# Scalar-engine order in the first mixer's prologue: the gates' Exp and Ln against the copies of the turned vectors and spatial weights

A Trainium2 kernel in raw Bass, reviewed for correctness before it was run.

## The reference

~~~python
import jax, jax.numpy as jnp
from jax import lax
import numpy as np
import math
D_MODEL = 1024
BATCH = 1
SEQ = 256
DEPTH = 2
N_EVEN = (DEPTH + 1) // 2
N_ODD = DEPTH // 2
A_WIDTH = D_MODEL // 2
A_HEADS = 4
A_HEAD_DIM = A_WIDTH // A_HEADS
MLSTM_CHUNK = 128
CONV_WIDTH = 5
B_WIDTH = D_MODEL - A_WIDTH
B_GROUPS = 4
B_GROUP_DIM = B_WIDTH // B_GROUPS
SGU_CHUNK = 128
AB_IN = 4 * A_WIDTH + 4 * A_HEADS + 2 * B_WIDTH
C_HEADS = 16
C_NOPE = 64
C_ROPE = 32
C_V = 64
Q_LORA = 384
KV_LORA = 256
C_IN = Q_LORA + KV_LORA + C_ROPE
ROPE_BASE = 10000.0
Q_BLOCK = 128
D_FF = 4 * D_MODEL
EPS = 1e-6
def rms_norm(x, g):
    xf = x.astype(jnp.float32)
    y = xf * lax.rsqrt(jnp.mean(xf * xf, axis=-1, keepdims=True) + EPS)
    return (y * g.astype(jnp.float32)).astype(x.dtype)
def centred_dwconv(x, w):
    pad = (w.shape[0] - 1) // 2
    return lax.conv_general_dilated(
        x, w[:, None, :].astype(x.dtype), window_strides=(1,),
        padding=[(pad, pad)], dimension_numbers=("NWC", "WIO", "NWC"),
        feature_group_count=x.shape[-1])
def mlstm_scan(q, k, v, log_i, log_f):
    bsz, nh, seq, dh = q.shape
    L = MLSTM_CHUNK
    nc = seq // L
    def to_chunks(t):
        return jnp.moveaxis(t.reshape(bsz, nh, nc, L, *t.shape[3:]), 2, 0)
    lower = jnp.tril(jnp.ones((L, L), dtype=bool))
    def step(carry, xs):
        C, n, m = carry
        qc, kc, vc, li, lf = xs
        b = jnp.cumsum(lf, axis=-1)
        dmat = jnp.where(lower, b[..., :, None] - b[..., None, :] + li[..., None, :], -jnp.inf)
        m_t = jnp.maximum(b + m[..., None], jnp.max(dmat, axis=-1))
        inter = jnp.exp(b + m[..., None] - m_t)
        s = jnp.einsum("bhtd,bhsd->bhts", qc, kc) * jnp.exp(dmat - m_t[..., None])
        num = (jnp.einsum("bhts,bhse->bhte", s, vc)
               + inter[..., None] * jnp.einsum("bhtd,bhde->bhte", qc, C))
        den = jnp.sum(s, axis=-1) + inter * jnp.einsum("bhtd,bhd->bht", qc, n)
        h = num / jnp.maximum(jnp.abs(den), jnp.exp(-m_t))[..., None]
        g = b[..., -1]
        w_log = g[..., None] - b + li
        m_new = jnp.maximum(g + m, jnp.max(w_log, axis=-1))
        decay = jnp.exp(g + m - m_new)
        w = jnp.exp(w_log - m_new[..., None])
        C_new = decay[..., None, None] * C + jnp.einsum("bhs,bhsd,bhse->bhde", w, kc, vc)
        n_new = decay[..., None] * n + jnp.einsum("bhs,bhsd->bhd", w, kc)
        return (C_new, n_new, m_new), h
    init = (jnp.zeros((bsz, nh, dh, dh), jnp.float32),
            jnp.zeros((bsz, nh, dh), jnp.float32),
            jnp.zeros((bsz, nh), jnp.float32))
    _, h = lax.scan(step, init, (to_chunks(q), to_chunks(k), to_chunks(v),
                                 to_chunks(log_i), to_chunks(log_f)))
    return jnp.moveaxis(h, 0, 2).reshape(bsz, nh, seq, dh)
def ab_mixer(h, w_in, conv_w, gate_b, head_g, v_g, ws, bs, w_out):
    bsz, seq, _ = h.shape
    p = h @ w_in
    qk, va, oa, gates, uv = jnp.split(
        p, [2 * A_WIDTH, 3 * A_WIDTH, 4 * A_WIDTH, 4 * A_WIDTH + 4 * A_HEADS], axis=-1)
    qk = jax.nn.silu(centred_dwconv(qk, conv_w))
    def heads(t):
        return t.reshape(bsz, seq, A_HEADS, A_HEAD_DIM).transpose(0, 2, 1, 3).astype(jnp.float32)
    q = heads(qk[..., :A_WIDTH]) * (A_HEAD_DIM ** -0.5)
    k = heads(qk[..., A_WIDTH:])
    v = heads(va)
    g = (gates + gate_b).astype(jnp.float32).reshape(bsz, seq, 4, A_HEADS).transpose(2, 0, 3, 1)
    li_f, lf_f = g[0], jax.nn.log_sigmoid(g[1])
    li_b, lf_b = g[2], jax.nn.log_sigmoid(g[3])
    h_fwd = mlstm_scan(q, k, v, li_f, lf_f)
    fl = lambda t: jnp.flip(t, axis=2)
    h_bwd = fl(mlstm_scan(fl(q), fl(k), fl(v), jnp.flip(li_b, -1), jnp.flip(lf_b, -1)))
    ha = rms_norm(h_fwd + h_bwd, head_g.reshape(A_HEADS, 1, A_HEAD_DIM))
    ha = ha.transpose(0, 2, 1, 3).reshape(bsz, seq, A_WIDTH).astype(h.dtype) * jax.nn.sigmoid(oa)
    u, vb = jnp.split(jax.nn.gelu(uv), 2, axis=-1)
    vb = rms_norm(vb.reshape(bsz, seq, B_GROUPS, B_GROUP_DIM), v_g.reshape(B_GROUPS, B_GROUP_DIM))
    vb = vb.reshape(bsz, seq // SGU_CHUNK, SGU_CHUNK, B_GROUPS, B_GROUP_DIM)
    sp = jnp.einsum("gts,bnsgc->bntgc", ws, vb) + bs.T[:, :, None]
    hb = u * sp.reshape(bsz, seq, B_WIDTH)
    return jnp.concatenate([ha, hb], axis=-1) @ w_out
def apply_rope(x, cos, sin):
    half = x.shape[-1] // 2
    x1, x2 = x[..., :half], x[..., half:]
    return jnp.concatenate([x1 * cos - x2 * sin, x1 * sin + x2 * cos], axis=-1).astype(x.dtype)
def mla_mixer(h, positions, w_in, q_g, kv_g, w_uq, w_ukv, w_out):
    bsz, seq, _ = h.shape
    cq, ckv, kr = jnp.split(h @ w_in, [Q_LORA, Q_LORA + KV_LORA], axis=-1)
    q = (rms_norm(cq, q_g) @ w_uq).reshape(bsz, seq, C_HEADS, C_NOPE + C_ROPE)
    kv = (rms_norm(ckv, kv_g) @ w_ukv).reshape(bsz, seq, C_HEADS, C_NOPE + C_V)
    half = C_ROPE // 2
    freq = ROPE_BASE ** (-jnp.arange(half, dtype=jnp.float32) / half)
    ang = positions.astype(jnp.float32)[..., None] * freq
    cos = jnp.cos(ang)[:, :, None, :]
    sin = jnp.sin(ang)[:, :, None, :]
    q_rope = apply_rope(q[..., C_NOPE:], cos, sin)
    k_rope = apply_rope(kr[:, :, None, :], cos, sin)
    qf = jnp.concatenate([q[..., :C_NOPE], q_rope], axis=-1)
    kf = jnp.concatenate([kv[..., :C_NOPE],
                          jnp.broadcast_to(k_rope, (bsz, seq, C_HEADS, C_ROPE))], axis=-1)
    v = kv[..., C_NOPE:]
    scale = (C_NOPE + C_ROPE) ** -0.5
    qb = jnp.moveaxis(qf.reshape(bsz, seq // Q_BLOCK, Q_BLOCK, C_HEADS, C_NOPE + C_ROPE), 1, 0)
    def attend(qblk):
        s = jnp.einsum("bqhd,bkhd->bhqk", qblk, kf, preferred_element_type=jnp.float32) * scale
        pr = jax.nn.softmax(s, axis=-1)
        return jnp.einsum("bhqk,bkhd->bqhd", pr.astype(v.dtype), v)
    o = lax.map(attend, qb)
    o = jnp.moveaxis(o, 0, 1).reshape(bsz, seq, C_HEADS * C_V)
    return o @ w_out
def first_inputs(seed: int = 0) -> dict:
    key = jax.random.key(seed)
    ks = iter(jax.random.split(key, 40))
    f32 = jnp.float32
    def nrm(shape, scale):
        return jax.random.normal(next(ks), shape, f32) * scale
    def gain(shape):
        return 1.0 + 0.02 * jax.random.normal(next(ks), shape, f32)
    x = jax.random.normal(next(ks), (BATCH, SEQ, D_MODEL), f32)
    offsets = jax.random.randint(next(ks), (BATCH, 1), 0, 1024, dtype=jnp.int32)
    positions = offsets + jnp.arange(SEQ, dtype=jnp.int32)[None, :]
    forget_b = jnp.linspace(3.0, 6.0, A_HEADS, dtype=f32)
    gate_b = jnp.concatenate([
        nrm((N_EVEN, A_HEADS), 0.1),
        forget_b + nrm((N_EVEN, A_HEADS), 0.1),
        nrm((N_EVEN, A_HEADS), 0.1),
        forget_b + nrm((N_EVEN, A_HEADS), 0.1)], axis=-1)
    return {
        "x": x,
        "positions": positions,
        "ab_norm": gain((N_EVEN, D_MODEL)),
        "ab_w_in": nrm((N_EVEN, D_MODEL, AB_IN), D_MODEL ** -0.5),
        "ab_conv": nrm((N_EVEN, CONV_WIDTH, 2 * A_WIDTH), CONV_WIDTH ** -0.5),
        "ab_gate_b": gate_b,
        "ab_head_g": gain((N_EVEN, A_WIDTH)),
        "ab_v_g": gain((N_EVEN, B_WIDTH)),
        "ab_ws": nrm((N_EVEN, B_GROUPS, SGU_CHUNK, SGU_CHUNK), SGU_CHUNK ** -0.5),
        "ab_bs": gain((N_EVEN, B_GROUPS, SGU_CHUNK)),
        "ab_w_out": nrm((N_EVEN, A_WIDTH + B_WIDTH, D_MODEL), (A_WIDTH + B_WIDTH) ** -0.5),
        "c_norm": gain((N_ODD, D_MODEL)),
        "c_w_in": nrm((N_ODD, D_MODEL, C_IN), D_MODEL ** -0.5),
        "c_q_g": gain((N_ODD, Q_LORA)),
        "c_kv_g": gain((N_ODD, KV_LORA)),
        "c_w_uq": nrm((N_ODD, Q_LORA, C_HEADS * (C_NOPE + C_ROPE)), Q_LORA ** -0.5),
        "c_w_ukv": nrm((N_ODD, KV_LORA, C_HEADS * (C_NOPE + C_V)), KV_LORA ** -0.5),
        "c_w_out": nrm((N_ODD, C_HEADS * C_V, D_MODEL), (C_HEADS * C_V) ** -0.5),
        "ffn_norm": gain((DEPTH, D_MODEL)),
        "ffn_w1": nrm((DEPTH, D_MODEL, D_FF), D_MODEL ** -0.5),
        "ffn_w2": nrm((DEPTH, D_FF, D_MODEL), D_FF ** -0.5),
        "final_norm": gain((D_MODEL,)),
    }
def first_block(x, positions, ab_norm, ab_w_in, ab_conv, ab_gate_b, ab_head_g, ab_v_g,
              ab_ws, ab_bs, ab_w_out, c_norm, c_w_in, c_q_g, c_kv_g, c_w_uq, c_w_ukv,
              c_w_out, ffn_norm, ffn_w1, ffn_w2, final_norm):
    for layer in range(DEPTH):
        j = layer // 2
        if layer % 2 == 0:
            x = x + ab_mixer(rms_norm(x, ab_norm[j]), ab_w_in[j], ab_conv[j], ab_gate_b[j],
                             ab_head_g[j], ab_v_g[j], ab_ws[j], ab_bs[j], ab_w_out[j])
        else:
            x = x + mla_mixer(rms_norm(x, c_norm[j]), positions, c_w_in[j], c_q_g[j],
                              c_kv_g[j], c_w_uq[j], c_w_ukv[j], c_w_out[j])
        hf = rms_norm(x, ffn_norm[layer])
        x = x + jnp.square(jax.nn.relu(hf @ ffn_w1[layer])) @ ffn_w2[layer]
    return rms_norm(x, final_norm)
DEPTH_2 = 1
N_HEADS = 16
HEAD_DIM = D_MODEL // N_HEADS
N_MIXERS = 2
CHUNK = 64
LEFT_CHUNKS = 8
BAND = (LEFT_CHUNKS + 1) * CHUNK
REL_CLIP = 128
N_REL = (CHUNK - 1) + REL_CLIP + 1
D_FF_2 = int(math.ceil(D_MODEL * 8 / 3 / 256) * 256)
N_A_LAYERS = (DEPTH_2 + N_MIXERS - 1) // N_MIXERS
RMS_EPS = 1e-6
def rms_norm_2(x, g):
    xf = x.astype(jnp.float32)
    y = xf * lax.rsqrt(jnp.mean(xf * xf, axis=-1, keepdims=True) + RMS_EPS)
    return (y * g.astype(jnp.float32)).astype(x.dtype)
def split_heads(h, w_qkv):
    b, s, _ = h.shape
    qkv = (h @ w_qkv).reshape(b, s, 3, N_HEADS, HEAD_DIM)
    qkv = jnp.transpose(qkv, (2, 0, 3, 1, 4))
    return qkv[0], qkv[1], qkv[2]
def merge_heads(o):
    b, h, s, d = o.shape
    return jnp.transpose(o, (0, 2, 1, 3)).reshape(b, s, h * d)
def chunk_relpos_attention(h, w_qkv, w_o, rel_bias):
    b, s, _ = h.shape
    n_chunks = s // CHUNK
    q, k, v = split_heads(h, w_qkv)
    i_idx = np.arange(CHUNK)[:, None]
    j_idx = np.arange(BAND)[None, :]
    rel = np.clip(LEFT_CHUNKS * CHUNK + i_idx - j_idx, -(CHUNK - 1), REL_CLIP) + (CHUNK - 1)
    bias = jnp.take(rel_bias, jnp.asarray(rel, dtype=jnp.int32), axis=1).astype(jnp.float32)
    scale = 1.0 / math.sqrt(HEAD_DIM)
    outs = []
    for c in range(n_chunks):
        k0 = max(0, (c - LEFT_CHUNKS) * CHUNK)
        k1 = (c + 1) * CHUNK
        n_keys = k1 - k0
        q_blk = q[:, :, c * CHUNK:(c + 1) * CHUNK]
        sc = jnp.einsum('bhqd,bhkd->bhqk', q_blk, k[:, :, k0:k1]).astype(jnp.float32) * scale
        sc = sc + bias[None, :, :, BAND - n_keys:]
        p = jax.nn.softmax(sc, axis=-1).astype(v.dtype)
        outs.append(jnp.einsum('bhqk,bhkd->bhqd', p, v[:, :, k0:k1]))
    o = jnp.concatenate(outs, axis=2)
    return merge_heads(o) @ w_o
def stick_breaking_attention(h, w_qkv, w_o):
    b, s, _ = h.shape
    q, k, v = split_heads(h, w_qkv)
    scale = 1.0 / math.sqrt(HEAD_DIM)
    outs = []
    for qb in range(s // Q_BLOCK):
        n_keys = (qb + 1) * Q_BLOCK
        q_blk = q[:, :, qb * Q_BLOCK:(qb + 1) * Q_BLOCK]
        z = jnp.einsum('bhqd,bhkd->bhqk', q_blk, k[:, :, :n_keys]).astype(jnp.float32) * scale
        t_pos = qb * Q_BLOCK + np.arange(Q_BLOCK)
        causal = jnp.asarray((np.arange(n_keys)[None, :] < t_pos[:, None])[None, None])
        log_keep = jnp.where(causal, jax.nn.log_sigmoid(-z), 0.0)
        suffix = lax.cumsum(log_keep, axis=3, reverse=True) - log_keep
        a = jnp.where(causal, jnp.exp(jax.nn.log_sigmoid(z) + suffix), 0.0).astype(v.dtype)
        outs.append(jnp.einsum('bhqk,bhkd->bhqd', a, v[:, :, :n_keys]))
    o = jnp.concatenate(outs, axis=2)
    return merge_heads(o) @ w_o
def swiglu(h, w_gate, w_up, w_down):
    return (jax.nn.silu(h @ w_gate) * (h @ w_up)) @ w_down
def second_inputs(seed: int = 0) -> dict:
    key = jax.random.key(seed)
    ks = jax.random.split(key, 12)
    d, f = D_MODEL, D_FF_2
    nrm = lambda k, shape, fan: jax.random.normal(k, shape, jnp.float32) * (fan ** -0.5)
    gain = lambda k: 1.0 + 0.02 * jax.random.normal(k, (DEPTH_2, d), jnp.float32)
    return {
        "x": jax.random.normal(ks[0], (BATCH, SEQ, d), jnp.float32),
        "g_pre_mix": gain(ks[1]),
        "g_post_mix": gain(ks[2]),
        "w_qkv": nrm(ks[3], (DEPTH_2, d, 3 * d), d),
        "w_o": nrm(ks[4], (DEPTH_2, d, d), d),
        "rel_bias": 0.5 * jax.random.normal(ks[5], (N_A_LAYERS, N_HEADS, N_REL), jnp.float32),
        "g_pre_ffn": gain(ks[6]),
        "g_post_ffn": gain(ks[7]),
        "w_gate": nrm(ks[8], (DEPTH_2, d, f), d),
        "w_up": nrm(ks[9], (DEPTH_2, d, f), d),
        "w_down": nrm(ks[10], (DEPTH_2, f, d), f),
    }
def second_block(x, g_pre_mix, g_post_mix, w_qkv, w_o, rel_bias, g_pre_ffn, g_post_ffn, w_gate, w_up, w_down):
    for i in range(DEPTH_2):
        h = rms_norm_2(x, g_pre_mix[i])
        if i % N_MIXERS == 0:
            m = chunk_relpos_attention(h, w_qkv[i], w_o[i], rel_bias[i // N_MIXERS])
        else:
            m = stick_breaking_attention(h, w_qkv[i], w_o[i])
        x = x + rms_norm_2(m, g_post_mix[i])
        h = rms_norm_2(x, g_pre_ffn[i])
        x = x + rms_norm_2(swiglu(h, w_gate[i], w_up[i], w_down[i]), g_post_ffn[i])
    return x
def setup_inputs(seed=0):
    out = dict(first_inputs(seed))
    for name, value in second_inputs(seed + 1).items():
        if name != "x":
            out[name + "_2"] = value
    return out
def reference(
    x, positions, ab_norm, ab_w_in, ab_conv, ab_gate_b, ab_head_g, ab_v_g, ab_ws, ab_bs,
    ab_w_out, c_norm, c_w_in, c_q_g, c_kv_g, c_w_uq, c_w_ukv, c_w_out, ffn_norm, ffn_w1, ffn_w2,
    final_norm, g_pre_mix_2, g_post_mix_2, w_qkv_2, w_o_2, rel_bias_2, g_pre_ffn_2,
    g_post_ffn_2, w_gate_2, w_up_2, w_down_2,
):
    x = first_block(
        x, positions, ab_norm, ab_w_in, ab_conv, ab_gate_b, ab_head_g, ab_v_g, ab_ws, ab_bs,
        ab_w_out, c_norm, c_w_in, c_q_g, c_kv_g, c_w_uq, c_w_ukv, c_w_out, ffn_norm, ffn_w1,
        ffn_w2, final_norm,
    )
    return second_block(
        x, g_pre_mix_2, g_post_mix_2, w_qkv_2, w_o_2, rel_bias_2, g_pre_ffn_2, g_post_ffn_2,
        w_gate_2, w_up_2, w_down_2,
    )
_drawn_inputs = setup_inputs
def setup_inputs(seed=0):
    import zlib
    import numpy as np
    out = dict(_drawn_inputs(seed))
    spreads = {}
    factors = {'ab_norm': 2.903,
     'ab_head_g': 7.141,
     'ab_v_g': 7.022,
     'ab_bs': 7.614,
     'c_norm': 8.0,
     'c_q_g': 8.0,
     'c_kv_g': 8.0,
     'g_pre_mix_2': 3.263,
     'g_post_mix_2': 3.514,
     'g_pre_ffn_2': 3.67,
     'g_post_ffn_2': 4.847}
    for name, (base, spread) in spreads.items():
        noise = np.random.default_rng([zlib.crc32(name.encode()), seed]).standard_normal(out[name].shape)
        drawn = base * np.exp(spread * noise) if base else spread * noise
        out[name] = __import__('jax').numpy.asarray(drawn.astype(out[name].dtype))
    for name, factor in factors.items():
        out[name] = (out[name] * factor).astype(out[name].dtype)
    return out
~~~

## The kernel before

This version passed the check below.

Parts that the change does not touch are left out, as marked.

~~~python
import math
from contextlib import ExitStack
import concourse.bass as bass
import numpy as np
from concourse import mybir
F32 = mybir.dt.float32
F32R = mybir.dt.float32r
I32 = mybir.dt.int32
ALU = mybir.AluOpType
ACT = mybir.ActivationFunctionType
AX = mybir.AxisListType
P = 128
D = 1024
KB = D // P
S = 256
TB = S // P
PIECE = 2048
RING = 3
EPS = 1e-6
NEG = -1.0e30
A_W, A_H, A_D, TAPS = 512, 4, 128, 5
PAD = (TAPS - 1) // 2
B_W, B_G = 512, 4
C_H, C_NOPE, C_ROPE, C_V = 16, 64, 32, 64
C_QK = C_NOPE + C_ROPE
HALF = C_ROPE // 2
Q_LORA, KV_LORA = 384, 256
C_IN = Q_LORA + KV_LORA + C_ROPE
CH = 256
D_FF = 4096
FC = D_FF // CH
H2, HD2, CHUNK = 16, 64, 64
REL_CLIP = 128
N_REL = CHUNK - 1 + REL_CLIP + 1
EXT = 384
QUAD = 32
ROWS = QUAD + A_H
D_FF2 = 2816
GC = D_FF2 // CH
P_QK, P_VA, P_VB, P_U, P_OA, P_AOUT = 0, 4, 6, 8, 10, 12
P_FFN0 = 16
P_CIN = P_FFN0 + 2 * FC
P_UQ = P_CIN + 3
P_UKV = P_UQ + 3
P_COUT = P_UKV + 2
# ... lines 46 to 49 left out
P_GLU = P_O2 + 4
PIECES = P_GLU + 3 * GC
QK_ORDER = (0, 2, 1, 3)
T_AB, T_AMIX, T_FFN0, T_C, T_LAT, T_CMIX, T_FFN1, T_2, T_2MIX, T_GLU = range(10)
T_BANKS = [4, 4, 4, 4, 2 * TB + 1, 4, 4, 4, 4, 4]
DIRECT = (T_CMIX, T_2MIX)
QF_BANKS = (0, 1, 0, 1, 0, 1, 0, 1)
QF_STEPS = {0: 2, 1: 3, 3: 4, 5: 5, 7: 6, 8: 7}
LATENT_Q, LATENT_KV = ((0,), (1, 2)), (3, 4)
LATENT_AT = ((4, 0), (5, 0), (5, S), (4, S), (5, 0))
UQ_BANKS = (6, 0, 2)
OUT2 = (0, 1, 6, 7)
T_BLOCKS = [8, 8, 8, 8, 5, 8, 8, 8, 8, 8]
VEC = {"ab_norm": 0, "ab_head_g": 8, "ab_bs": 12, "c_norm": 16, "c_q_g": 24, "c_kv_g": 27,
       "ffn_norm": 29, "g_pre_mix_2": 45, "g_pre_ffn_2": 53, "final_norm": 61, "ab_conv": 69}
VECS = 69 + TAPS * KB
JOBS = {}
# ... lines 67 to 72 left out
JOB_AT = {name: i for i, name in enumerate(JOBS)}
SS_ACT = ["ab0", "ab1", "ffn00", "ffn01", "c0", "c1", "ckv0", "cq0", "ckv1", "cq1", "ffn10", "ffn11", "fin0", "fin1",
          "pre0", "pre1", "pm0", "pm1h", "pm1", "glu0", "glu1", "pf0", "pf1h", "pf1"]
SQUARED = ("ffn00", "ffn01", "ffn10", "ffn11")
SS_DVE = ["vb", "ha"]
X_AT = {"ffn0": 0, "c": 4, "ffn1": 8, "fin": 12, "pre": 16, "glu": 20, "out": 24}
XN_AT = {T_AMIX: 0, T_LAT: 2}
ACC_AT = (0, 3, 6, 9, 12, 14)
PAIRS = {t: (2, 3, 0, 1) if t == T_AMIX else tuple(range(T_BANKS[t])) for t in range(len(T_BANKS))}
TWO_PI = 2 * math.pi
# ... lines 83 to 85 left out
ROUND = 1.5 * 2.0 ** 23
PI_IN = 3.1415925
def build(nc, d, out):
    ctx = ExitStack()
    with ctx:
        def sb(name, shape, dt=F32):
            return ctx.enter_context(nc.sbuf_tensor(name, shape, dt))
        def sem(name):
            return ctx.enter_context(nc.semaphore(name))
        psum = ctx.enter_context(nc.psum_tensor("psum", [P, 8, 512], F32))
# ... lines 96 to 133 left out
        m_dram = nc.dram_tensor("m_scratch", (A_H, 2, 3, P), F32, kind="Internal")
        rel_dram = nc.dram_tensor("rel_scratch", (H2, EXT), F32, kind="Internal")
        ARENA = 16640
# ... lines 137 to 168 left out
        i_row = ca(S)
        g_abs = ca(S)
        g_exp = ca(S)
        g_ln = ca(S)
        cumf = ca(S)
        a_row = ca(S)
        m_row = ca(S)
        mt_row = ca(S)
        ones_row = ca(S)
        a_col = ca(TB, ROWS)
        e_col = ca(TB, ROWS)
        dmax = ca(2)
        dinv = ca(2)
# ... lines 182 to 259 left out
        gates_done = sem("gates_done")
        gate_abs = sem("gate_abs")
        gate_ln = sem("gate_ln")
        rows_ready = sem("rows_ready")
        cols_turned = sem("cols_turned")
# ... lines 265 to 332 left out
        SRC = {}
# ... lines 334 to 491 left out
            sp.wait_ge(x_stored, 16 * 2 * TB)
        @block.gpsimd
        def _(pool):
            steps = [0]
            def step(ins):
                steps[0] += 1
                ins.then_inc(pool_step, 1)
                pool.wait_ge(pool_step, steps[0])
            pool.memset(ones[:, :], 1.0).then_inc(ones_ready, 1)
            step(pool.memset(ident[:, :], 0.0))
            pool.affine_select(out=ident[:, :], in_=ident[:, :], compare_op=ALU.not_equal, fill=1.0, base=0,
                               pattern=[[-1, P]], channel_multiplier=1).then_inc(ident_ready, 1)
            step(pool.memset(mhalf[:, :], -0.5))
            step(pool.memset(mone[:, :], -1.0))
            for t in (g_hi, g_lo):
                ins = pool.memset(t[:, 0:2, :].bitcast(F32), 0.0)
                ins.then_inc(gw_zero, 1)
            def rms(name):
                c0, n, w = JOBS[name]
                if name in SS_ACT:
                    pool.wait_ge(ss_act, SS_ACT.index(name) + 1)
                else:
                    pool.wait_ge(ss_dve, SS_DVE.index(name) + 1)
                step(pool.tensor_scalar(msq[:, c0:c0 + n], ssq[:, c0:c0 + n], 1.0 / w, EPS, ALU.mult, ALU.add))
                power = mone[:, :] if name in SQUARED else mhalf[:, 0:n]
                pool.tensor_tensor(rstd[:, c0:c0 + n], msq[:, c0:c0 + n], power, ALU.pow)\
                    .then_inc(rstd_ready, 1)
            rms("ab0")
            rms("ab1")
            for i in range(HALF):
                ins = pool.memset(freq[:, i:i + 1], float(np.float32(10000.0) ** np.float32(-i / HALF)))
            ins.then_inc(consts_ready, 1)
            def conv(j):
                pool.wait_ge(taps_ready, j + 1)
                dst = qk_conv[:, 2 * QK_ORDER[j] + 1, :]
                for t in range(1, TAPS):
                    ins = pool.tensor_tensor(dst, dst, taps[:, j % 2, (t - 1) * S:t * S], ALU.add)
                    if t < TAPS - 1:
                        step(ins)
                ins.then_inc(conv_pool, 1)
            pool.wait_ge(rows_ready, 1)
            m_out = m_dram.ap()
            for back, b, n, t0 in ((0, 0, 2, 0), (1, 1, 2, 0), (0, 2, 1, P), (1, 0, 1, 0)):
                pool.dma_start(m_out[:, back, b:b + n, :],
                               m_row[back * QUAD:back * QUAD + A_H, t0:t0 + n * P].rearrange("h (b t) -> h b t", b=n))\
                    .then_inc(m_stored, 16)
            conv(0)
            pool.wait_ge(vecs_turned, 2)
            pool.wait_ge(m_stored, 64)
            for back in range(2):
                pool.dma_start(decay[back], bass.AP(m_dram, back * 3 * P, [[0, P], [6 * P, A_H], [1, 3 * P]]))\
                    .then_inc(m_spread[back], 16)
            conv(1)
            for back in range(2):
                pool.wait_ge(m_spread[back], 16)
                for b in (0, 2):
                    own = decay[back][:, :, b * P:(b + 1) * P]
                    ins = pool.affine_select(out=own, in_=own, compare_op=ALU.is_ge, fill=-NEG, base=0,
                                             pattern=[[0, A_H], [(1, -1)[back], P]],
                                             channel_multiplier=(-1, 1)[back])
                ins.then_inc(m_masked, 1)
            conv(2)
            conv(3)
            rms("vb")
            c0 = JOBS["vb"][0]
            groups = vb[:, :, :].rearrange("p t (g c) -> p (t g) c", g=B_G)
            pool.wait_ge(rstd_ready, JOB_AT["vb"] + 1)
            pool.wait_ge(vg_loaded, 16)
            step(pool.tensor_tensor(groups, groups,
                                    rstd[:, c0:c0 + 8].unsqueeze(2).to_broadcast([P, 8, 128]), ALU.mult))
            pool.tensor_tensor(vb[:, :, :], vb[:, :, :], vg_row.unsqueeze(1).to_broadcast([P, TB, B_W]),
                               ALU.mult).then_inc(vbn_ready, 1)
            rms("ha")
            rms("ffn00")
            rms("ffn01")
            pool.wait_ge(rel_built, 1)
            pool.dma_start(rel_dram.ap(), rel_ext[:, :]).then_inc(rel_stored, 16)
            for name in ("c0", "c1"):
                rms(name)
            for tb in range(TB):
                rms(f"ckv{tb}")
                rms(f"cq{tb}")
                cq, c = JOBS[f"cq{tb}"][0], JOBS[f"c{tb}"][0]
                pool.wait_ge(rstd_ready, JOB_AT[f"cq{tb}"] + 1)
                pool.tensor_scalar(q_scale[:, tb:tb + 1], rstd[:, cq:cq + 1], float(C_QK) ** -0.5, rstd[:, c:c + 1],
                                   ALU.mult, ALU.mult).then_inc(q_scaled, 1)
            pool.wait_ge(krT_ready, 1)
            pool.dma_start(kfT[C_NOPE:C_QK, 0:C_H, :],
                           krT[C_NOPE:C_QK, :].unsqueeze(1).to_broadcast([C_ROPE, C_H, S])).then_inc(kfT_rope, 16)
            for name in ("ffn10", "ffn11", "fin0", "fin1", "pre0", "pre1"):
                if name == "ffn10":
                    pool.wait_ge(at_pv[0], C_H)
                    pool.wait_ge(rel_stored, 16)
                    pool.dma_start(bias2[:, :, :], bass.AP(rel_dram, 0, [[1, P], [EXT, H2], [1, S]]))\
                        .then_inc(bias_loaded, 16)
                    pool.dma_start(fin_row, d["final_norm"].partition_broadcast(P)).then_inc(rows2_loaded, 16)
                    pool.dma_start(pm_row, d["g_post_mix_2"][0].partition_broadcast(P)).then_inc(rows2_loaded, 16)
                    pool.dma_start(pf_row, d["g_post_ffn_2"][0].partition_broadcast(P)).then_inc(rows2_loaded, 16)
                    pool.wait_ge(bias_loaded, 16)
                    pool.memset(bias2[0:CHUNK, :, 0:S - P - CHUNK], NEG).then_inc(bias_ready, 1)
                rms(name)
            def rms_halves(name, i):
                c0, _, w = JOBS[name]
                pool.wait_ge(ss_act, SS_ACT.index(f"{name}h") + 1)
                step(pool.tensor_scalar(msq_h[:, i:i + 1], ssq_h[:, i:i + 1], 1.0 / w, EPS, ALU.mult, ALU.add))
                pool.wait_ge(ss_act, SS_ACT.index(name) + 1)
                step(pool.tensor_scalar(msq[:, c0:c0 + 1], ssq[:, c0:c0 + 1], 1.0 / w, msq_h[:, i:i + 1],
                                        ALU.mult, ALU.add))
                pool.tensor_tensor(rstd[:, c0:c0 + 1], msq[:, c0:c0 + 1], mhalf[:, 0:1], ALU.pow)\
                    .then_inc(rstd_ready, 1)
            rms("pm0")
            rms_halves("pm1", 0)
            rms("glu0")
            rms("glu1")
            rms("pf0")
            rms_halves("pf1", 1)
        @block.scalar
        def _(act):
            steps = [0]
            def step(ins):
                steps[0] += 1
                ins.then_inc(act_step, 1)
                act.wait_ge(act_step, steps[0])
            def hi(n):
                if n >= PIECES:
                    return
                act.wait_ge(arrived[n % RING], 16 * (n // RING + 1))
                if n >= RING:
                    act.wait_ge(piece_used, n - RING + 1)
                for dst, src in zip(views(n, w_hi, False), views(n, raw, True)):
                    ins = act.activation(dst, src, ACT.Copy)
                ins.then_inc(hi_ready, 1)
            def hi_quarter(n, c):
                if c == 0:
                    act.wait_ge(arrived[n % RING], 16 * (n // RING + 1))
                    act.wait_ge(piece_used, n - RING + 1)
                cs = slice(c * PIECE // 4, (c + 1) * PIECE // 4)
                ins = act.activation(w_hi[:, n % RING, cs], raw[:, n % RING, cs], ACT.Copy)
                if c == 3:
                    ins.then_inc(hi_ready, 1)
            def hi_loop(n0, i):
                slot = n0 % RING
                act.wait_ge(arrived[slot], 16 * (n0 // RING + 1) + 32 * i)
                act.wait_ge(piece_used, n0 - RING + 1 + 6 * i)
                act.activation(w_hi[:, slot, :], raw[:, slot, :], ACT.Copy).then_inc(hi_ready, 1)
            def turn(t, *part_of):
                part_of = part_of or (None,)
                for at, q in list(enumerate(PAIRS[t]))[slice(*part_of)]:
                    act.wait_ge(turned, turned_base(t) + at + 1)
                    if t == T_FFN0 and q == PAIRS[T_AMIX][3]:
                        act.wait_ge(piece_used, P_AOUT + 4)
                    for k in range(2 * q, min(2 * q + 2, T_BLOCKS[t])):
                        g = gain(t, k)
                        ins = act.activation(h_hi[:, k, :], bank(4 + q)[:, (k % 2) * S:(k % 2 + 1) * S], ACT.Copy,
                                             scale=1.0 if g is None else g)
                    ins.then_inc(h_hi_ready, 1)
            def mix_hi(t, q, pv, b):
                act.wait_ge(pv, 4 * q + 4)
                act.activation(mix_part(t, q, h_hi, g_hi), blocks(b), ACT.Copy).then_inc(h_hi_ready, 1)
            sums = [0]
            def squares(src, c, scale=1.0, to=ssq):
                if sums[0]:
                    act.wait_ge(ss_act, sums[0])
                sums[0] += 1
                act.activation(junk[:, 0:src.shape[-1]], src, ACT.Square, scale=scale,
                               accum_out=to[:, c:c + 1]).then_inc(ss_act, 1)
            def squares_x(jobs, x_at, done=(2, 4)):
                for tb in range(TB):
                    act.wait_ge(x_ready, x_at + done[tb])
                    squares(x[:, tb, :], JOBS[jobs[tb]][0])
            def row_out(n, b):
                act.wait_ge(row_spread, n + 1)
                act.activation(r_row[:, :], bank(b)[:, 0:S], ACT.Copy).then_inc(row_ready, 1)
            def rs(name, i=0):
                c = JOBS[name][0] + i
                return rstd[:, c:c + 1]
            load_vec(act, "ab_norm").then_inc(norm_loaded, 16)
            act.dma_start(gw_raw[:, :, :], w_in[:, :, 4 * A_W:4 * A_W + 16]).then_inc(gw_loaded, 16)
            act.wait_ge(vecs_turned, 1)
            act.activation(cols[:, 0:KB], bank(0)[:, 0:KB], ACT.Copy).then_inc(cols_ready, 1)
            act.wait_ge(cols_ready, 1)
            turn(T_AB, 0, 1)
            for c in range(1, 4):
                act.wait_ge(first_part[c] if c < 3 else arrived[0], 16)
                cs = slice(c * PIECE // 4, (c + 1) * PIECE // 4)
                act.activation(w_hi[:, 0, cs], raw[:, 0, cs], ACT.Copy).then_inc(hi_part if c < 3 else hi_ready, 1)
                turn(T_AB, c, c + 1)
            act.wait_ge(gw_loaded, 16)
            act.wait_ge(gw_zero, 1)
            for q in range(2):
                ins = act.activation(gate_groups(q, gw_hi), gate_groups(q, None), ACT.Copy)
            ins.then_inc(gw_hi_ready, 1)
            for c in range(4):
                act.wait_ge(x_loaded[c], 16)
            for tb in range(TB):
                squares(x[:, tb, :], JOBS["ab0"][0] + tb)
            act.wait_ge(arrived[2], 16)
            act.wait_ge(hi_half, 2)
            act.activation(w_hi[:, 2, :], raw[:, 2, :], ACT.Copy).then_inc(hi_ready, 2)
            row_out(0, 6)
            act.wait_ge(vecs_turned, 2)
            act.activation(wsT[:, :, :], bank(1).rearrange("p (g t) -> p g t", g=B_G), ACT.Copy)
            act.activation(cols[:, KB:], bank(3)[:, KB:VECS], ACT.Copy).then_inc(cols_ready, 1)
            act.wait_ge(gate_abs, 1)
            step(act.activation(g_exp[0:ROWS, :], g_abs[0:ROWS, :], ACT.Exp, scale=-1.0))
            act.activation(g_ln[0:ROWS, :], g_exp[0:ROWS, :], ACT.Ln, bias=1.0).then_inc(gate_ln, 1)
            def silu(j):
                act.wait_ge(conv_done, j + 1)
                act.wait_ge(conv_pool, j + 1)
                b0 = 2 * QK_ORDER[j]
                act.activation(qkT[:, b0:b0 + 2, :], qk_conv[:, b0:b0 + 2, :], ACT.Silu)\
                    .then_inc(silu_done, 1)
            def conv_taps(j):
                b = 2 * QK_ORDER[j] + 1
                act.wait_ge(evac_qk, j + 1)
                if j >= 2:
                    act.wait_ge(conv_pool, j - 1)
                for t in range(TAPS):
                    dst = taps[:, j % 2, (t - 1) * S:t * S] if t else qk_conv[:, b, :]
                    ins = act.activation(dst, qk_pad[:, b, t:t + S], ACT.Copy, scale=col("ab_conv", 8 * t + b))
                ins.then_inc(taps_ready, 1)
            hi(P_QK + RING)
            for j in range(1, 4):
                hi(P_QK + j + RING)
                conv_taps(j - 1)
            act.wait_ge(rstd_ready, JOB_AT["ab1"] + 1)
            hi(P_VA + RING)
            conv_taps(3)
            silu(0)
            silu(1)
            act.wait_ge(piece_used, P_VA + 2)
            for tb in range(TB):
                act.activation(v_ext[:, tb, :, 0:A_D], bank(4 + tb).rearrange("p (h e) -> p h e", h=A_H), ACT.Copy,
                               scale=rs(f"ab{tb}"))\
                    .then_inc(evac_v, 1)
            hi(P_VA + 1 + RING)
            act.wait_ge(cols_turned, 1)
            tc = bank(6)[:, 0:4 * ROWS].rearrange("p (q t e) -> p q t e", q=2, t=TB)
            act.activation(a_col[:, :, :], tc[:, 0], ACT.Copy).then_inc(gcols_ready, 1)
            act.activation(e_col[:, :, :], tc[:, 1], ACT.Exp, scale=-1.0).then_inc(gcols_ready, 1)
            act.wait_ge(gcols_ready, 2)
            def decay_of(u):
                h, back = u // 2, u % 2
                act.wait_ge(m_masked, back + 1)
                w = decay[back][:, h, :]
                at = back * QUAD + h
                for s0, (c0, c1) in enumerate([((0, 256), (256, 384)), ((0, 128), (128, 384))][back]):
                    ins = act.activation(w[:, c0:c1], w[:, c0:c1], ACT.Exp, bias=a_col[:, s0, at:at + 1], scale=-1.0)
                ins.then_inc(w_ready, 1)
            for u in range(4):
                decay_of(u)
            hi(P_VB + RING)
            act.wait_ge(piece_used, P_VB + 2)
            for tb in range(TB):
                act.activation(vb[:, tb, :], bank(tb), ACT.Gelu_apprx_tanh, scale=rs(f"ab{tb}"))\
                    .then_inc(evac_vb, 1)
            hi(P_VB + 1 + RING)
            silu(2)
            silu(3)
            for u in range(4, 2 * A_H):
                decay_of(u)
            hi(P_U + RING)
            act.wait_ge(piece_used, P_U + 2)
            for tb in range(TB):
                act.activation(u_act[:, tb, :], bank(6 + tb), ACT.Gelu_apprx_tanh, scale=rs(f"ab{tb}"))\
                    .then_inc(evac_u, 1)
            hi(P_U + 1 + RING)
            hi(P_OA + RING)
            turn(T_AMIX, 0, 2)
            act.wait_ge(piece_used, P_OA + 2)
            for tb in range(TB):
                act.activation(oa[:, tb, :], bank(tb), ACT.Sigmoid, scale=rs(f"ab{tb}")).then_inc(evac_oa, 1)
            hi(P_OA + 1 + RING)
            hi(P_AOUT + RING)
            turn(T_AMIX, 2, 4)
            for j in range(1, 3):
                hi(P_AOUT + j + RING)
            def sines():
                act.wait_ge(trig_in, 1)
                act.activation(trig[:, :, :, :], ang2[:, :, :, :], ACT.Sin).then_inc(trig_ready, 1)
            def ffn(first, hb, t, jobs, x_at, between=None):
                turn(t)
                hi(first + RING - 1)
                squares_x(jobs, x_at, (3, 4))
                def hidden(c, r):
                    act.wait_ge(mul_out, hb + c + 1)
                    act.activation(g_hi[:, r, :], g_mul[:, r, :], ACT.Copy).then_inc(g_hi_ready, 1)
                hidden(0, 0)
                hi(first + RING)
                def chunk(c, j, i):
                    n = first + 1 + 2 * j
                    hidden(c + 1, (j + 1) % 3)
                    if isinstance(i, int):
                        hi(n + 6 * i + RING)
                        hi(n + 6 * i + 1 + RING)
                    else:
                        hi_loop(n + RING, i)
                        hi_loop(n + 1 + RING, i)
                for j in range(3):
                    chunk(j, j, 0)
                if between:
                    between()
                with act.Fori(1, (FC - 1) // 3) as i:
                    for j in range(3):
                        chunk(3 * i + j, j, i)
            ffn(P_FFN0, 0, T_FFN0, ("ffn00", "ffn01"), X_AT["ffn0"], sines)
            turn(T_C)
            hi(P_CIN + RING - 1)
            squares_x(("c0", "c1"), X_AT["c"], (3, 4))
            act.wait_ge(rstd_ready, JOB_AT["c1"] + 1)
            hi(P_CIN + RING)
            def squares_latent(tb):
                act.wait_ge(xn_ready, XN_AT[T_LAT] + tb + 1)
                for name, b, w in (("ckv", 1, KV_LORA), ("cq", 0, Q_LORA)):
                    squares(bank(2 * tb + b)[:, 0:w], JOBS[f"{name}{tb}"][0], rs(f"c{tb}"))
            def turn_latent_q(tb):
                for n, ks in enumerate(LATENT_Q):
                    act.wait_ge(turned, turned_base(T_LAT) + 2 * tb + n + 1)
                    for k in ks:
                        b, at = LATENT_AT[k]
                        ins = act.activation(h_hi[:, k, tb * P:(tb + 1) * P],
                                             bank(b)[:, at + tb * P:at + (tb + 1) * P], ACT.Copy,
                                             scale=gain(T_LAT, k))
                    ins.then_inc(h_hi_ready, 1)
            def turn_latent_kv():
                act.wait_ge(turned, turned_base(T_LAT + 1))
                for k in LATENT_KV:
                    b, at = LATENT_AT[k]
                    ins = act.activation(h_hi[:, k, :], bank(b)[:, at:at + S], ACT.Copy, scale=gain(T_LAT, k))
                ins.then_inc(h_hi_ready, 1)
            turn_latent_q(0)
            squares_latent(0)
            hi(P_CIN + 1 + RING)
            turn_latent_q(1)
            squares_latent(1)
            hi(P_CIN + 2 + RING)
            def q_out(j):
                act.wait_ge(piece_used, P_UQ + j + 1)
                act.wait_ge(q_scaled, 2)
                for tb in range(TB):
                    ins = act.activation(q_tok[:, tb, j * 512:(j + 1) * 512], bank(UQ_BANKS[j] + tb), ACT.Copy,
                                         scale=q_scale[:, tb:tb + 1])
                ins.then_inc(evac_q, 1)
            hi(P_UQ + RING)
            q_out(0)
            act.wait_ge(krr_turned, 1)
            act.activation(krT[C_NOPE:C_QK, :], psum[C_NOPE:C_QK, 4, 0:S], ACT.Copy).then_inc(krT_ready, 1)
            turn_latent_kv()
            for j in range(1, 3):
                q_out(j)
                hi(P_UQ + j + RING)
            def k_out(j):
                act.wait_ge(k_made, j + 1)
                act.activation(kfT[0:C_NOPE, 8 * j:8 * j + 8:2, :],
                               bank((6, 2)[j], 2)[0:C_NOPE, :].rearrange("p (h t) -> p h t", h=4), ACT.Copy)\
                    .then_inc(evac_k, 1)
            def qf_out(n):
                act.wait_ge(qf_turned, n + 1)
                act.activation(qfT[0:C_QK, 2 * n:2 * n + 2, :],
                               bank(QF_BANKS[n])[0:C_QK, :].rearrange("p (h t) -> p h t", h=2), ACT.Copy)\
                    .then_inc(qf_ready, 1)
            k_out(0)
            act.activation(junk[:, 512:513], mone[:, 0:1], ACT.Exp)
            hi_quarter(P_COUT + 1, 0)
            hi_quarter(P_COUT + 1, 1)
            k_out(1)
            qf_out(1)
            hi_quarter(P_COUT + 1, 2)
            hi_quarter(P_COUT + 1, 3)
            act.wait_ge(piece_used, P_UKV + 2)
            for half in range(TB):
                ins = act.activation(v_tok[:, half, 512:], bank(4 + half), ACT.Copy)
            ins.then_inc(evac_vc1, 1)
            def exp_c(h):
                act.wait_ge(at_max[0], h + 1)
                if h >= 3:
                    act.wait_ge(at_pt[0], h - 2)
                for qb in range(2):
                    ins = act.activation(prob[:, h % 3, qb * S:(qb + 1) * S], bank(6 + h % 2)[:, qb * S:(qb + 1) * S],
                                         ACT.Exp, bias=nmax[:, qb, h:h + 1], accum_out=psm[:, qb, h:h + 1])
                ins.then_inc(at_exp[0], 1)
            def copy_pc(h):
                act.wait_ge(at_pt[0], h + 1)
                if h >= 4:
                    act.wait_ge(at_pv[0], h - 3)
                act.activation(probT_of(h), bank(2 + h % 2), ACT.Copy).then_inc(at_ptsb[0], 1)
            for i in range(C_H + 2):
                if i >= 2:
                    copy_pc(i - 2)
                if i < C_H:
                    exp_c(i)
                if QF_STEPS.get(i, 0) % 2:
                    qf_out(QF_STEPS[i])
                if 6 <= i < 10:
                    hi_quarter(P_COUT + 2, i - 6)
                if i % 4 == 2 and i >= 6 and i < C_H:
                    mix_hi(T_CMIX, i // 4 - 1, at_pv[0], 4 + (i // 4 - 1) % 2)
            mix_hi(T_CMIX, 3, at_pv[0], 5)
            for j in range(3):
                hi(P_COUT + j + RING)
            ffn(P_FFN1, FC, T_FFN1, ("ffn10", "ffn11"), X_AT["ffn1"])
            turn(T_2)
            hi(P_V2 + RING - 1)
            squares_x(("fin0", "fin1"), X_AT["fin"], (3, 4))
            hi(P_V2 + RING)
            squares_x(("pre0", "pre1"), X_AT["pre"])
            for n in range(2):
# ... lines 899 to 902 left out
                for tb in range(TB):
                    act.activation(v2[:, tb, n * 512:(n + 1) * 512], bank(2 * n + tb), ACT.Copy,
                                   scale=r_both[:, tb:tb + 1]).then_inc(evac_v2, 1)
                hi(P_V2 + 2 * n + 1 + RING)
                if n == 0:
# ... lines 908 to 913 left out
            def exp2(h):
# ... lines 915 to 917 left out
                for qb, (c0, c1) in enumerate(((0, P), (P, 3 * P))):
                    ins = act.activation(prob2[:, h % 4, c0:c1], s2[:, h % 2, c0:c1], ACT.Exp, scale=-1.0,
                                         bias=nmax2[:, qb, h:h + 1], accum_out=psm2[:, qb, h:h + 1])
                ins.then_inc(at_exp[1], 1)
            for j in range(8):
# ... lines 923 to 957 left out
            def turn_glu(tb):
                for q in range(KB // 2):
                    act.wait_ge(turned, turned_base(T_GLU) + tb * KB // 2 + q + 1)
                    for k in (2 * q, 2 * q + 1):
                        at = (k % 2) * S + tb * P
                        ins = act.activation(h_hi[:, k, tb * P:(tb + 1) * P], bank(4 + q)[:, at:at + P], ACT.Copy,
                                             scale=gain(T_GLU, k))
                    ins.then_inc(h_hi_ready, 1)
            squares_0(4, "pm0", 1.0)
# ... lines 967 to 1014 left out
        def _(dve):
# ... lines 1016 to 1083 left out
            step(dve.memset(v_ext[:, :, :, A_D:A_D + 1], 1.0))
            step(dve.memset(ones_row[0:ROWS, :], 1.0))
            for t in (cumf, m_row):
                step(dve.memset(t[0:ROWS, :], 0.0))
            dve.memset(gb_col[0:ROWS, :], 0.0).then_inc(rows_zero, 1)
            dve.wait_ge(cols_ready, 1)
            def first_low(c):
# ... lines 1091 to 1119 left out
            dve.wait_ge(ab_small, 64)
            fg = f_row[0:ROWS, :]
            step(dve.tensor_tensor(fg, bank(7)[0:ROWS, 0:S], r_row[0:ROWS, :], ALU.mult))
            dve.tensor_tensor(i_row[0:ROWS, :], bank(7)[2 * QUAD:2 * QUAD + ROWS, 0:S],
                              r_row[2 * QUAD:2 * QUAD + ROWS, :], ALU.mult)
            step(dve.tensor_scalar(fg, fg, gb_col[0:ROWS, 1:2], None, ALU.add))
            dve.scalar_tensor_tensor(out=g_abs[0:ROWS, :], in0=fg, scalar=-1.0, in1=fg, op0=ALU.mult, op1=ALU.max)\
                .then_inc(gate_abs, 1)
            lo(2)
            dve.wait_ge(gate_ln, 1)
            step(dve.scalar_tensor_tensor(out=fg, in0=fg, scalar=0.0, in1=g_ln[0:ROWS, :], op0=ALU.min,
                                          op1=ALU.subtract))
            one = ones_row[0:ROWS, :]
            fore, back_ = slice(0, A_H), slice(QUAD, ROWS)
            step(dve.tensor_tensor_scan(cumf[fore, :], one[fore, :], f_row[fore, :], 0.0, ALU.mult, ALU.add))
            step(dve.tensor_tensor_scan(cumf[back_, ::-1], one[back_, :], f_row[back_, ::-1], 0.0, ALU.mult, ALU.add))
            step(dve.scalar_tensor_tensor(out=a_row[0:ROWS, :], in0=i_row[0:ROWS, :], scalar=gb_col[0:ROWS, 0:1],
                                          in1=cumf[0:ROWS, :], op0=ALU.add, op1=ALU.subtract))
            step(dve.tensor_tensor_scan(m_row[fore, :], a_row[fore, :], a_row[fore, :], 0.0, ALU.max, ALU.max))
            step(dve.tensor_tensor_scan(m_row[back_, ::-1], a_row[back_, ::-1], a_row[back_, ::-1], 0.0,
                                        ALU.max, ALU.max))
            dve.tensor_tensor(mt_row[0:ROWS, :], cumf[0:ROWS, :], m_row[0:ROWS, :], ALU.add).then_inc(rows_ready, 1)
            def qk_out(j):
                dve.wait_ge(piece_used, P_QK + j + 1)
# ... lines 1144 to 1593 left out
        def _(pe):
# ... lines 1595 to 1849 left out
            for q, rows in enumerate((a_row, mt_row)):
                for tb in range(TB):
                    at = (2 * q + tb) * ROWS
                    ins = pe.transpose(bank(6)[:, at:at + ROWS], rows[0:ROWS, tb * P:(tb + 1) * P],
                                       ident[0:ROWS, 0:ROWS])
            ins.then_inc(cols_turned, 1)
            moving(P_VA, (4, 5))
# ... lines 1857 to 2294 left out
_INS = ["x", "positions", "ab_norm", "ab_w_in", "ab_conv", "ab_gate_b", "ab_head_g", "ab_v_g", "ab_ws", "ab_bs",
# ... lines 2296 to 2298 left out
def kernel(**inputs):
# ... lines 2300 to 2305 left out
    for name in _INS:
        a = _np.ascontiguousarray(inputs[name])
        arrays[f"in_{name}"] = a
        d[name] = nc.dram_tensor(f"in_{name}", a.shape, _mybir.dt.from_np(a.dtype), kind="ExternalInput").ap()
    out = nc.dram_tensor("out", (1, S, D), _mybir.dt.float32, kind="ExternalOutput").ap()
# ... lines 2311 to 2314 left out
~~~

## The change

The forget-gate chain runs from `g_abs` on the vector engine, through Exp and Ln on the scalar engine, back to the vector engine's scans, and then to the decay rows that pool stores and spreads. The change issues those two activations directly after `row_out(0, 6)`. They no longer queue behind the wait for `vecs_turned` and the two PSUM copies into `wsT` and `cols`. The scans can then start earlier, while the copies, whose results are needed later, fill the time behind them. No arithmetic changes.

~~~diff
--- before.py
+++ after.py
@@ -688,14 +688,14 @@
             act.wait_ge(arrived[2], 16)
             act.wait_ge(hi_half, 2)
             act.activation(w_hi[:, 2, :], raw[:, 2, :], ACT.Copy).then_inc(hi_ready, 2)
             row_out(0, 6)
+            act.wait_ge(gate_abs, 1)
+            step(act.activation(g_exp[0:ROWS, :], g_abs[0:ROWS, :], ACT.Exp, scale=-1.0))
+            act.activation(g_ln[0:ROWS, :], g_exp[0:ROWS, :], ACT.Ln, bias=1.0).then_inc(gate_ln, 1)
             act.wait_ge(vecs_turned, 2)
             act.activation(wsT[:, :, :], bank(1).rearrange("p (g t) -> p g t", g=B_G), ACT.Copy)
             act.activation(cols[:, KB:], bank(3)[:, KB:VECS], ACT.Copy).then_inc(cols_ready, 1)
-            act.wait_ge(gate_abs, 1)
-            step(act.activation(g_exp[0:ROWS, :], g_abs[0:ROWS, :], ACT.Exp, scale=-1.0))
-            act.activation(g_ln[0:ROWS, :], g_exp[0:ROWS, :], ACT.Ln, bias=1.0).then_inc(gate_ln, 1)
             def silu(j):
                 act.wait_ge(conv_done, j + 1)
                 act.wait_ge(conv_pool, j + 1)
                 b0 = 2 * QK_ORDER[j]
~~~

## The check

The check is the build for the chip, then a run in the instruction-level simulator with its race detector on. The run must end, and the outputs must be finite and agree with the reference within bounds. The ways it can end:

A. it passes
B. a data race: two accesses to the same memory (SBUF, PSUM or DRAM) that nothing orders, a PSUM bank conflict among them
C. a semaphore race: a wait that different increments can meet, or an increment or clear that is not ordered with a wait and can change what the wait sees
D. deadlock or hang: instructions wait on each other for ever, whether the build finds the cycle, the simulator stops, or the run times out
E. NaN or inf turns up in an output or on the way
F. wrong values: finite, but they differ from the reference by more than the check allows
G. a read of memory that was never written or still holds another tile's data, or an access out of bounds
H. the build refuses the kernel: no space, an operand or instruction that the hardware rules do not allow, or a check of the builder such as low-precision accumulation
I. the chip stops the program with an error

## The review, before the run

The change moves two activations and their waits within the scalar engine's stream. Operands, shapes, activation functions and increment counts stay the same. What can change is the set of orderings that the old position supplied.

**Gate data.**
- `g_abs` is written by the vector engine with `.then_inc(gate_abs, 1)` and read after `act.wait_ge(gate_abs, 1)`.
- `g_exp` to Ln is ordered by `step(...)`.
- `g_ln` is released by `gate_ln`, which the vector engine awaits.
- All of this is intact. `r_row`, which the vector engine needs for `fg`, comes from `row_out(0, 6)`, still ahead of the new wait.

**Counts.** `gate_abs`, `gate_ln`, `act_step` and `cols_ready` each receive the same increments. `steps[0]` is counted in program order, so the step values still match. No semaphore race is visible.

**Deadlock.** The scalar engine now blocks on `gate_abs` before it raises `cols_ready` to 2.
- This hangs only if the gate matmul or the vector engine's work before `gate_abs` waits for `cols_ready` 2. One way would be the tensor engine wanting bank 1 or 3 free before it computes the gates in bank 7.
- The visible vector code needs `ab_small`, bank 7 and `r_row`. The bias is `gb_col`, not `cols`.
- Part of that stream and the tensor engine's order are not shown, so some risk remains.

**PSUM.** Exp and Ln touch only SBUF. Banks 1 and 3 are now read later. Their next writer is safe if it waits for that copy, or for a later scalar instruction whose position relative to the copy is unchanged.

**`cols`, written and read by the scalar engine.** This is the doubtful place.
- `act.activation(cols[:, KB:], bank(3)[:, KB:VECS], ACT.Copy)` writes columns 8 to 108.
- `conv_taps(0)` reads columns 69 onward through `scale=col("ab_conv", 8 * t + b)`.
- The Trainium skill's VectorE page reports a scalar-engine statistic read stale as the next op's `scale` when no semaphore stands between them.
- The kernel respects this elsewhere. It has `act.wait_ge(cols_ready, 1)` after the first `cols` copy, `act.wait_ge(gcols_ready, 2)` before `a_col` is a bias, and a wait on `ss_act` before `junk` is rewritten.
- No `act.wait_ge(cols_ready, 2)` appears before `conv_taps`.

Before the change two paths covered this read:
1. `step(Exp)` stood behind the copy, so waiting for Exp's completion also covered the earlier copy in the in-order engine.
2. Ln's `gate_ln` followed the copy. The vector engine waits for it before the scans, and `qk_out(0)` follows, so `evac_qk` carried the order back.

After the change both signals precede the copy. The remaining waits before `conv_taps(0)`, apart from those on `arrived`, are:
- `hi(3)`, needing `piece_used` 1;
- `hi(4)`, needing `piece_used` 2;
- `evac_qk` 1.

Pieces 0 and 1 were split before the copy. These waits would order it if the tensor engine waits for `cols_ready` 2 before finishing piece 1, or the vector engine does so before `qk_out(0)`.

The transposes sit in banks 1 and 3. With `QK_ORDER = (0, 2, 1, 3)` and a bank per entry, pieces 0 and 1 would use banks 0 and 2. The tensor engine would then first need banks 1 and 3 for pieces 2 and 3, which is too late. That mapping is inferred, not shown.

The vector engine's half of the convolution probably reads the same taps. It too may have relied on `gate_ln`.

**Pool.** It waits for `vecs_turned` 2 itself before the decay spread, so buffer reuse there does not depend on the moved lines.

**Numerics and reads.** In simulated order the copy still runs before the taps, so values would likely be right. Wrong values, NaN or a refused build are unlikely.

The place that deserves the least trust is the second `cols` copy against its reads as the `ab_conv` scale.

A 0.36, B 0.48, C 0.02, D 0.10, E 0.005, F 0.015, G 0.01, H 0.005, I 0.005.

Forecast: B.

## The result

The version failed with a data race.

~~~text
RaceCondition: Single-core race (core 0)
READ(cols) without proper synchronization with prior op WRITE(cols) which is Activation instruction #24, but this READ is only synchronized with Activation instructions through #22.
Prior Instruction I-628 : ACT Activation out=[dt.float32@cols_set+8:[[109, 128], [1, 101]]] in=[dt.float32@psum_set+1544:[[4096, 128], [1, 101]], 0, 1, 0] func=ActivationFunctionType.Copy  update:S[cols_ready]++1
Current Instruction I-636 : ACT Activation wait:S[evac_qk]>=1 out=[dt.float32@arena_set+2336:[[16640, 128], [1, 256]]] in=[dt.float32@arena_set+260:[[16640, 128], [1, 256]], 0, dt.float32@cols_set+70:[[109, 128], [1, 1]], 0] func=ActivationFunctionType.Copy 
~~~

## The repair

A later version passed the same check. Against the failing version:

~~~diff
--- before.py
+++ after.py
@@ -705,18 +705,19 @@
                 b = 2 * QK_ORDER[j] + 1
                 act.wait_ge(evac_qk, j + 1)
                 if j >= 2:
                     act.wait_ge(conv_pool, j - 1)
                 for t in range(TAPS):
                     dst = taps[:, j % 2, (t - 1) * S:t * S] if t else qk_conv[:, b, :]
                     ins = act.activation(dst, qk_pad[:, b, t:t + S], ACT.Copy, scale=col("ab_conv", 8 * t + b))
                 ins.then_inc(taps_ready, 1)
             hi(P_QK + RING)
+            act.wait_ge(cols_ready, 2)
             for j in range(1, 4):
                 hi(P_QK + j + RING)
                 conv_taps(j - 1)
             act.wait_ge(rstd_ready, JOB_AT["ab1"] + 1)
             hi(P_VA + RING)
             conv_taps(3)
             silu(0)
             silu(1)
             act.wait_ge(piece_used, P_VA + 2)
~~~

## Why

**The lines.** The second `cols` copy is `act.activation(cols[:, KB:], bank(3)[:, KB:VECS], ACT.Copy).then_inc(cols_ready, 1)`. The read is in `conv_taps`, through `scale=col("ab_conv", 8 * t + b)`. Both run on the scalar engine, and in the failing version no wait that the reader performs implies the copy has finished.

**Matching the message.**
- I-628 writes 101 columns from `cols_set+8`, out of `psum_set+1544`. With `KB` = 8, `VECS` = 69 + 5·8 = 109 and 3·512 + 8 = 1544, that is the copy from `bank(3)`.
- I-636 waits for `evac_qk` at 1 and reads column 70. In `conv_taps(0)` the wait is `j + 1` = 1 and b = 2·`QK_ORDER[0]` + 1 = 1. The first tap therefore reads 69 + 8·0 + 1 = 70, taking `col` to add the index to `VEC`, as its name and use suggest. Column 70 lies inside 8 to 108.

**Why "through #22".** The copy is Activation #24. In the changed order the four activations stand as Exp, Ln, `wsT` copy, `cols` copy. Counting back from #24 gives `wsT` #23, Ln #22 and Exp #21.

So the read is ordered after Ln and nothing later. That fits one path:
1. Ln raises `gate_ln`.
2. The vector engine waits for it before the scans.
3. `qk_out` stands behind the scans in the vector engine's code.
4. `evac_qk`, whose increment is left out above and is taken to come from `qk_out`, returns to the scalar engine.

The waits inside `hi(3)` and `hi(4)` (on `arrived`, and on `piece_used` at 1 and 2) add nothing beyond #22, or the message would name a later number.

**Why the old order passed.** There the four stood as `wsT`, `cols`, Exp, Ln. The same path through Ln then covered the copy two places before it, and the `step` after Exp covered it too. Neither is raised by the `cols` copy itself. Both protected it only because the copy came first. The change kept every semaphore and moved both signals ahead of the write.

**The repair.** One line does it: `act.wait_ge(cols_ready, 2)`, placed before the loop whose first trip calls `conv_taps(0)`.
- The visible increments of `cols_ready` are the early copy of columns 0 to 7 and this copy. Taking these as the only two, the value 2 means the copy itself has completed.
- This is a real ordering between write and read, and it cures the fault rather than hiding it. It serves the later `conv_taps` calls as well, since they follow in the same stream.
- It cannot block on itself: the copy stands earlier in the scalar engine's code, so the waits in front of the copy also stand before the new wait.

The repair leaves the reordering as it was. As that version passed, the earlier Exp and Ln cause no deadlock. Putting the wait after `hi(P_QK + RING)` rather than before it has nothing to do with correctness, because the activations of `hi` do not read `cols`.

**Not settled.** The tensor engine's waits are left out, so why `piece_used` gave no cover is inferred. Whether the vector engine's part of the convolution reads `cols` is not shown. The passing version needed no further wait there.

## On a chip

The Trainium skill's VectorE page reports a scalar-engine accumulator output read stale as the next op's `scale` when no semaphore intervenes, so this kind of read can go wrong on silicon. Here the activations of `hi(3)` and `hi(4)` and a wait on `evac_qk` lie between write and read, so a stale tap is unlikely in practice, but no semaphore rules it out. No chip run is shown.

## The review in hindsight

The review named the cause and the letter. The deciding step was to ask what had ordered the `cols` copy before its reads. It answered that `step(Exp)` "stood behind the copy" and that "Ln's `gate_ln` followed the copy", and then that "both signals precede the copy". The tool's "through #22" agrees with the second path: counting back from #24, #22 is Ln.

It also supported the point from the kernel's own habit, citing `act.wait_ge(cols_ready, 1)` and `act.wait_ge(gcols_ready, 2)`, and noting that no `act.wait_ge(cols_ready, 2)` exists before `conv_taps`. That missing line is exactly the repair.

Its remaining doubt, 0.36 for a pass, rested on whether the tensor engine waits for `cols_ready` 2 before finishing piece 1, or the vector engine does so before `qk_out(0)`. Those lines are left out above, so the doubt was fair. The bank-per-entry mapping it used was marked as inferred, and the outcome is consistent with it without proving it.

One remark stays without support: "The vector engine's half of the convolution probably reads the same taps." No run shows a race there, and the repaired version passed with a wait added on the scalar engine only.

## What to carry to other kernels

When an instruction that raises a semaphore moves ahead of its neighbours, list every write it used to follow, because a wait on that semaphore may also have covered those writes. For each such write, find its readers and ask which wait still implies that it has finished. Include readers on the same engine and operands such as `scale` and `bias`: program order alone did not satisfy the race detector here. A wait on the writer's own semaphore, at a count that cannot be reached without that write, does not depend on where such a neighbour stands.
